# A change to a kernel

A Trainium2 kernel in raw Bass. Each change is traced through the code before it is run; then its result is given, and at the end why.

## The inputs

From the reference program:

~~~python
D_MODEL = 1024
BATCH = 1
SEQ = 512
DEPTH = 1
DEC_BATCH = 8
DEC_SEQ = 4
PAST_LEN = 4096
PAGE_SIZE = 128
HEAD_DIM = 64
MIX_WIDTH = D_MODEL
ML_WIDTH = D_MODEL // 4
ML_HEADS = ML_WIDTH // HEAD_DIM
ML_CHUNK = 64
LRU_WIDTH = D_MODEL // 4
LRU_BLOCKS = LRU_WIDTH // HEAD_DIM
LRU_C = 8.0
CONV_W = 4
NSA_WIDTH = MIX_WIDTH - ML_WIDTH - LRU_WIDTH
NSA_HEADS = NSA_WIDTH // HEAD_DIM
NSA_KV_HEADS = 2
NSA_REP = NSA_HEADS // NSA_KV_HEADS
NSA_KV_WIDTH = NSA_KV_HEADS * HEAD_DIM
CMP_BLK = 32
CMP_HID = 2 * HEAD_DIM
SLC_BLK = 64
N_SEL = 16
WINDOW = 512
WIN_QBLK = 128
SEL_QBLK = 128
FORCE_BONUS = 100.0
XA_HEADS = 4
XA_HEAD_DIM = 128
XA_INNER = XA_HEADS * XA_HEAD_DIM
N_MEM = 256
N_GROUPS = 4
EXP_PER_GROUP = 4
N_EXPERTS = N_GROUPS * EXP_PER_GROUP
EXP_FF = 256
TOP_FINE = 2
EPS = 1e-6
NEG = -1e30
IN_NAMES = ('ml_q', 'ml_k', 'ml_v', 'ml_o', 'ml_i', 'ml_f', 'lru_x', 'lru_g', 'nsa_q', 'k_cmp', 'v_cmp', 'k_slc', 'v_slc', 'k_win', 'v_win', 'nsa_gate')
~~~

The reference program's inputs, by name, type and shape:

~~~text
x_prompt: float32 [1, 512, 1024]
x_sample: float32 [8, 4, 1024]
cache_nsa_kv: float32 [1, 320, 128, 4, 2, 64]
state_nsa_win: float32 [1, 8, 512, 2, 2, 64]
state_mlstm_C: float32 [1, 8, 4, 64, 64]
state_mlstm_n: float32 [1, 8, 4, 64]
state_mlstm_m: float32 [1, 8, 4]
state_rglru_h: float32 [1, 8, 256]
state_rglru_conv: float32 [1, 8, 3, 256]
cache_mem_kv: float32 [1, 8, 256, 2, 4, 128]
page_table: int32 [8, 32]
mem_prompt: float32 [1, 256, 1024]
norm_mix: float32 [1, 1024]
w_in: float32 [1, 1024, 2848]
ml_i_bias: float32 [1, 4]
ml_f_bias: float32 [1, 4]
conv_w: float32 [1, 4, 256]
conv_b: float32 [1, 256]
lru_wa: float32 [1, 4, 64, 64]
lru_ba: float32 [1, 256]
lru_wx: float32 [1, 4, 64, 64]
lru_bx: float32 [1, 256]
lru_lambda: float32 [1, 256]
phi_w1: float32 [1, 2, 2048, 128]
phi_b1: float32 [1, 2, 128]
phi_w2: float32 [1, 2, 128, 64]
cmp_pos: float32 [1, 2, 32, 64]
mix_norm: float32 [1, 1024]
w_out: float32 [1, 1024, 1024]
norm_xa: float32 [1, 1024]
norm_mem: float32 [1, 1024]
xa_wq: float32 [1, 1024, 512]
xa_wkv: float32 [1, 1024, 1024]
xa_wo: float32 [1, 512, 1024]
norm_ffn: float32 [1, 1024]
router_gw: float32 [1, 1024, 4]
router_gb: float32 [1, 4]
router_ew: float32 [1, 1024, 16]
router_eb: float32 [1, 16]
exp_w_gate: float32 [1, 16, 1024, 256]
exp_w_up: float32 [1, 16, 1024, 256]
exp_w_down: float32 [1, 16, 256, 1024]
final_norm: float32 [1024]
~~~

## The kernel

This version passes the check below. Parts that the changes do not touch are left out, as marked.

~~~python
from contextlib import ExitStack
import numpy as np
import concourse.bass as bass
from concourse import mybir
F32 = mybir.dt.float32
I32 = mybir.dt.int32
F32R = mybir.dt.float32r
ALU = mybir.AluOpType
ACT = mybir.ActivationFunctionType
AX = mybir.AxisListType.X
P = 128
D = 1024
KT = D // P
TP = 512
NB, ST = 8, 4
TS = NB * ST
NT = TP + TS
QT = TP // P
HD = 64
MLH = 4
G, REP = 2, 4
PAGE, PAST = 128, 4096
NPB = PAST // PAGE
CT = PAST // 256
NCB = PAST // 32
PCB = TP // 32
WIN = 512
XH, XD, NM = 4, 128, 256
NE, FF = 16, 256
NOV = (2 * NT) // (P + 1)
NSL = NE + NOV
HALF = NT // 2
EPS = 1e-6
NEG = -1e30
RING = 4
# ... lines 36 to 41 left out
CONST = {}
_at = 0
for _name, _n in (("ident", P), ("ones", P), ("headones", P), ("causal", P), ("blocked", P), ("eps", 1),
# ... lines 45 to 48 left out
    if _name == "before":
        NCST = _at
    CONST[_name] = (_at, _n)
# ... lines 52 to 85 left out
    new = np.empty((32, NB, TS))
# ... lines 87 to 106 left out
    past = (slope[:, None] * (np.arange(PAST)[None, :] - qpos[:, None])).astype(np.float32)
# ... lines 108 to 112 left out
class Chain:
    def __init__(self, eng, sem, base=0):
        self.eng, self.sem, self.base, self.n = eng, sem, base, 0
    def step(self, ins):
        self.n += 1
        ins.then_inc(self.sem, 1)
        self.eng.wait_ge(self.sem, self.base + self.n)
class Semaphores:
    def __init__(self, nc):
        self.nc, self.part = nc, []
    def __call__(self, name):
        self.part.append(self.nc.alloc_semaphore(name=name))
        return self.part[-1]
    def keep(self):
        self.part = []
    def end_part(self):
        self.nc.clear_and_free_semaphores(self.part)
        self.part = []
        self.nc.all_engine_barrier()
def build(nc, I, O, K):
    with ExitStack() as ctx:
        sem = Semaphores(nc)
        def sb(name, shape, dt=F32):
            return ctx.enter_context(nc.sbuf_tensor(name, shape, dt))
        bank = [ctx.enter_context(nc.psum_tensor(f"bank{n}", [P, 512], F32)) for n in range(8)]
        gemm_big, gemm_small = bank[0:2], bank[2:4]
        work = bank[4:8]
        cst = sb("cst", [P, NCST])
# ... lines 141 to 143 left out
        yT = sb("yT", [P, KT, NT])
        memtok = sb("memtok", [P, 2, 2 * XH * XD])
        def const(name, rows=P):
            o, n = CONST[name]
            return cst[0:rows, o:o + n]
        ident = const("ident")
# ... lines 150 to 153 left out
        stage, first, dmas = {}, RING, 0
# ... lines 155 to 211 left out
        def act_copy(act, dst, par, n=NT):
# ... lines 213 to 215 left out
        def dve_copy(dve, dst, par, n=NT):
# ... lines 217 to 227 left out
        stdt = sb("stdt", [P, NT])
# ... lines 229 to 287 left out
        def store(eng, dst, src, scattered=False):
            stores[0] += 16
            return eng.dma_start(dst, src, allow_slow_non_contiguous=scattered).then_inc(out_dma, 16)
        QB = sb("QB", [P, NB, 32])
        ksn, kwn = sb("ksn", [P, TS]), sb("kwn", [P, TS])
        vnew = sb("vnew", [TS, 2, P])
        gq = sb("gq", [32, NB, 3])
# ... lines 295 to 313 left out
            turned, turned_out = sem("turned"), sem("turned_out")
# ... lines 315 to 668 left out
                        def step(x, t):
                            return x[:, k, TP:NT].rearrange("p (b t) -> p b t", t=ST)[:, :, t]
# ... lines 671 to 820 left out
                    def scores(n):
                        h, kt = steps[n]
                        k, o = h // 2, HD * (h % 2)
                        if kt == 0:
                            if h:
                                pe.wait_ge(e_ready, QT * h)
                            pe.matmul(work[0][:, 0:TP], const(f"head{h}", MLH), mx[:, 0:TP],
                                      start=True, stop=True).then_inc(mb_ready, 1)
                        if n == 0:
                            pe.wait_ge(samp_w, 1)
                        if n >= 2:
                            pe.wait_ge(w_ready, n - 1)
                        pe.matmul(work[1 + n % 2][:, 0:TP - P * kt], pT[o:o + HD, T_K + k, P * kt:P * kt + P],
                                  pT[o:o + HD, T_Q + k, P * kt:TP], start=True, stop=True).then_inc(s_ready, 1)
# ... lines 835 to 1077 left out
        with ExitStack() as c5:
# ... lines 1079 to 1091 left out
            with nc.Block() as block:
# ... lines 1093 to 1134 left out
                def _(dve):
# ... lines 1136 to 1151 left out
                    for g in range(G):
                        rows = slice(HD * g, HD * g + HD)
                        for r in range(REP):
                            at = 16 * g + ST * r
# ... lines 1156 to 1176 left out
        with ExitStack() as c6:
# ... lines 1178 to 1187 left out
            cs_mm, nchain, c_exp, pc_mm, pc_out = (
                sem(f"nsa_{n}") for n in ("cs_mm", "chain", "c_exp", "pc_mm", "pc_out"))
            s_mm, s_max, p_exp, d_ready, pt_mm, pt_out, pv_mm, y_out, pc_ready = (
# ... lines 1191 to 1193 left out
            with nc.Block() as block:
# ... lines 1195 to 1199 left out
                def _(pe):
                    pe.wait_ge(qz_zero, 1)
                    pe.wait_ge(qz_ready, 1)
                    for qt in range(QT):
                        for r in range(REP):
                            for g in range(G):
                                at = PCB * (REP * qt + r)
# ... lines 1207 to 1216 left out
                    def scores(n):
                        r, br, qt, g = steps6[n]
                        if n >= 4:
                            pe.wait_ge(s_max, n - 3)
                        pe.matmul(work[n % 4][:, 0:P * qt + P], qz[:, g, r, P * qt:P * qt + P],
                                  pT[:, (T_KS, T_KW)[br], 0:P * qt + P],
                                  start=True, stop=True).then_inc(s_mm, 1)
                    def values(n):
                        r, br, qt, g = steps6[n]
# ... lines 1226 to 1241 left out
                    for n, (r, br, qt, g) in enumerate(steps6):
# ... lines 1243 to 1246 left out
                        if n >= 2:
                            pe.wait_ge(pt_out, n - 1)
# ... lines 1249 to 1251 left out
                        mm.then_inc(pt_mm, 1)
# ... lines 1253 to 1256 left out
                def _(act):
# ... lines 1258 to 1265 left out
                    for n, (r, br, qt, g) in enumerate(steps6):
# ... lines 1267 to 1269 left out
                        act.wait_ge(pt_mm, n + 1)
                        if n >= 2:
                            act.wait_ge(pv_mm, n - 1)
                        act.activation(PT[:, n % 2, 0:L], gemm_small[n % 2][:, 0:L], ACT.Copy).then_inc(pt_out, 1)
# ... lines 1274 to 1278 left out
                    act.activation(yT[:, 7, 0:TP], gemm_big[1][:, :], ACT.Copy).then_inc(y_out, 1)
                @block.vector
                def _(dve):
# ... lines 1282 to 1286 left out
                    dve.wait_ge(cs_mm, 2)
# ... lines 1288 to 1293 left out
                    flat = sc[:, :, :, :, :].rearrange("p q g r n -> p (q g r) n")
# ... lines 1295 to 1313 left out
                    def top(n):
                        r, br, qt, g = steps6[n]
                        L = P * qt + P
                        dve.wait_ge(s_mm, n + 1)
                        if n >= 4:
                            dve.wait_ge(pt_mm, n - 3)
# ... lines 1320 to 1335 left out
        with ExitStack() as c7:
            def t7(name, shape, dt=F32):
                return c7.enter_context(nc.sbuf_tensor(name, shape, dt))
            R = 32
            w1 = [t7(f"w1s{kv}", [P, 16, P]) for kv in range(2)]
            w2 = t7("w2s", [P, 3, P])
            both = t7("both", [2 * R, PAST])
            ss, past = both[0:R, :], both[R:2 * R, :]
            sw = t7("sw", [R, WIN])
            sn = t7("sn", [R, 2, TS])
            rawc = t7("rawc", [P, CT // 2, 2, 2, P])
            kv = t7("kv", [P, CT, 2, 2, P])
            rw = t7("rw", [P, 4, 2, P])
            ZT = t7("ZTs", [P, 2, 16, G, NCB])
# ... lines 1350 to 1362 stand in the diff
            c7_const, s_w2z, s_w2 = sem("past_here"), sem("w2s_zero"), sem("phis_here")
            rawc_here = [sem(f"rawc_here{j}") for j in range(CT)]
            raw0_here = [sem(f"raw0_here{j}") for j in range(CT // 2)]
            kv_here = [sem(f"kv_here{j}") for j in range(CT // 2)]
# ... lines 1367 to 1385 stand in the diff
            def page_numbers(eng_type, b, j):
                _, page = nc.values_load_multi_w_load_instructions(
                    pages[0:1, bass.ds(b * NPB + 2 * j, 16)], engines=[eng_type],
                    min_val=0,
                    max_val=I["cache_nsa_kv"].shape[1] - 1)
                return page
            def page_half(eng, dst, page, half, kinds):
                return eng.dma_start(dst[64 * half:64 * half + 64, :, :, :].rearrange("p a c n -> p a (c n)"),
                                    cache[bass.ds(page, 1), :, :, kinds, :].rearrange(
# ... lines 1395 to 1397 left out
            def load_raw(eng, kind, here, b, tiles, turned):
                for j in tiles:
                    if j % 8 == 0:
                        page = page_numbers(kind, b, j)
                    if turned is not None:
                        eng.wait_ge(z_mm, turned + (j + 1))
                        eng.wait_ge(pg_here, 16)
                    for half in range(2):
# ... lines 1406 to 1412 stand in the diff
            def copy_z(copy, eng, b, tiles, who):
                for j in tiles:
                    if COPIER[j] != who:
                        continue
                    eng.wait_ge(z_mm, b * CT + (j + 1))
                    for g in range(G):
                        for a in range(2):
                            ins = copy(ZT[HD * a:HD * a + HD, :, :, g, 8 * j:8 * j + 8],
                                       work[j % 2][HD * g:HD * g + HD, 256 * a:256 * a + 256].rearrange(
                                           "p (v n c) -> p v c n", v=2, c=16))
                    ins.then_inc(z_out[who], 1)
            with nc.Block() as block:
                @block.sync
                def _(sp):
                    sp.dma_start(past[:, :], K["past"]).then_inc(c7_const, 16)
                    sp.wait_ge(s_w2z, 1)
                    load_phi(sp, w1, w2, s_w2)
                    sp.wait_ge(pg_here, 16)
                    def load_kv(b):
                        sp.wait_ge(o_mm, b * NPT_ + 2)
                        sp.dma_start(rw[:, :, :, :], I["state_nsa_win"][0, bass.ds(b, 1)].rearrange(
                            "b (c p) v g d -> p (b c) v (g d)", p=P)).then_inc(rw_here, 16)
# ... lines 1435 to 1441 stand in the diff
                    with sp.Fori(0, NB) as b:
                        load_kv(b)
                @block.gpsimd
                def _(pool):
                    pool.memset(w2[:, :, :], 0.0).then_inc(s_w2z, 1)
                    pool.wait_ge(pg_here, 16)
                    load_raw(pool, POOL, lambda j: rawc_here[j], 0, early, None)
                    load_raw(pool, POOL, lambda j: rawc_here[j], 1, early, 0)
                    with pool.Fori(0, NB - 2) as b:
                        load_raw(pool, POOL, lambda j: rawc_here[j], b + 1, late, b * CT)
                        load_raw(pool, POOL, lambda j: rawc_here[j], b + 2, early, b * CT + CT)
                    load_raw(pool, POOL, lambda j: rawc_here[j], NB - 1, late, (NB - 2) * CT)
# ... lines 1454 to 1464 stand in the diff
                            if j >= 2:
                                copied(pe, b, j - 2)
# ... lines 1467 to 1569 stand in the diff
                                                 work[2][:, 256 * kv_:256 * kv_ + 256], ACT.Gelu_apprx_tanh,
# ... lines 1571 to 1599 stand in the diff
                        act.wait_ge(m_ready, b * 2 + 2)
                        act.activation(sn[:, 0, :], sn[:, 0, :], ACT.Exp, bias=st[:, 4:5], accum_out=st[:, 6:7])\
                            .then_inc(e_ready, 1)
# ... lines 1603 to 1673 stand in the diff
                        dve.tensor_scalar(st[:, 7:8], st[:, 12:13], -1.0, None, ALU.mult).then_inc(m_ready, 1)
                        masked(1)
# ... lines 1676 to 1719 stand in the diff
        NR, NQ = 4 + NE, QT + 1
        rb = ctx.enter_context(nc.sbuf_tensor("rb", [P, NR], F32))
        with ExitStack() as c8:
            nparts = [c8.enter_context(nc.sbuf_tensor(n, [P, KT, NT], F32R)) for n in ("n_high", "n_low")]
# ... lines 1724 to 1737 left out
            with nc.Block() as block:
# ... lines 1739 to 1779 left out
                def _(act):
                    for k in range(KT):
                        act.activation(nT[:, k, :], yT[:, k, :], ACT.Square).then_inc(hsq, 1)
# ... lines 1783 to 1792 left out
                def _(dve):
# ... lines 1794 to 1797 left out
                    dve.reciprocal(hstd[:, :], hstd[:, :]).then_inc(hinv, 1)
                    before = x_cuts[0]
                    for k in range(KT + 2):
                        if k < KT:
                            dve.wait_ge(hspread, k + 1)
                            for i in range(2):
                                half = slice(HALF * i, HALF * i + HALF)
# ... lines 1805 to 1830 left out
            with ExitStack() as c9:
# ... lines 1832 to 1856 left out
                with nc.Block() as block:
# ... lines 1858 to 1869 left out
                    def _(pe):
# ... lines 1871 to 1877 left out
                        def scores(n):
                            h, qt = steps9[n]
                            if n >= 4:
                                pe.wait_ge(xp_exp, n - 3)
                            pe.matmul(work[n % 4][:, 0:NM], qx[:, h, P * qt:P * qt + P], KTx[:, h, :],
                                      start=True, stop=True).then_inc(xs_mm, 1)
                        def values(n):
                            h, qt = steps9[n]
                            if qt == 0 and h >= 2:
                                pe.wait_ge(xo_out, h - 1)
                            pe.wait_ge(xt_out, n + 1)
                            for c in range(2):
                                mm = pe.matmul(gemm_big[h % 2][:, P * qt:P * qt + P],
                                               memtok[:, c, 512 + P * h:512 + P * h + P],
                                               PTx[:, n % 2, P * c:P * c + P], start=(c == 0), stop=(c == 1))
                            mm.then_inc(xv_mm, 1)
# ... lines 1894 to 1912 left out
                        def turn(b):
                            pe.wait_ge(kx_here[b % 2], 16 * (b // 2 + 1))
                            if b:
                                pe.wait_ge(sk_out, 2 * b)
                            for i in range(2):
                                for h in (2 * i, 2 * i + 1):
                                    for c in range(2):
                                        at = NM * (h % 2) + P * c
                                        mm = pe.transpose(work[i][:, at:at + P], kx[:, b % 2, c, P * h:P * h + P], ident)
                                mm.then_inc(sk_mm, 1)
# ... lines 1923 to 2297 left out
                    def turned(n):
                        act.wait_ge(xt_mm, n + 1)
                        act.activation(XT[:, n % 2, 0:4, :], work[0][:, :].rearrange("p (k t) -> p k t", k=4), ACT.Copy)\
                            .then_inc(xt_act, 1)
# ... lines 2302 to 2427 left out
                    def turned(n):
                        dve.wait_ge(xt_mm, n + 1)
                        dve.tensor_copy(XT[:, n % 2, 4:8, :], work[1][:, :].rearrange("p (k t) -> p k t", k=4))\
                            .then_inc(xt_dve, 1)
# ... lines 2432 to 2491 left out
    arrays, ins = {}, {}
# ... lines 2493 to 2495 left out
        ins[name] = nc.dram_tensor(f"in_{name}", a.shape, mybir.dt.from_np(a.dtype), kind="ExternalInput").ap()
# ... lines 2497 to 2502 left out
    for name, shape in _OUTS:
# ... lines 2504 to 2507 left out
~~~

## The check

Each version is built for the chip and then run in the instruction-level simulator with its race detector on. The run must end, and the outputs must be finite and agree with the reference within bounds. A version can fail by a data race, a semaphore race, a deadlock, NaN or inf, wrong values, a read of memory that it has not written, or a refusal by the build. The simulator fills memory that was never written with NaN and refuses most reads of bytes that still belong to an earlier tile.

## Change 1, to the kernel above

~~~diff
--- before.py
+++ after.py
@@ -1350,13 +1350,12 @@
             hid = t7("hids", [P, 2, G, NCB])
             kc = t7("kcs", [P, NCB])
             vc = t7("vcs", [NCB, P])
-            Qb = t7("Qb", [P, R])
             KTb = t7("KTb", [P, 2, 512])
-            PTs = t7("PTs", [P, 2, 512])
+            PTs, PT0 = t7("PTs", [P, 2, 8 * R]), t7("PT0", [P, 3 * R])
             pn = t7("pn", [R, NCB])
             sel = t7("sel", [R, 4, 65])
             top8 = t7("top8", [R, 2, 8])
-            bnb = stdt[0:R, NB * NPB:NB * NPB + TS + 1]
+            bnb = stdt[0:R, NB * NPB:NB * NPB + 1]
             st = t7("st", [R, 18])
             Os = t7("Os", [R, P])
             rawc2 = ring[:, :, :, :].rearrange("p u k n -> p (u k n)").rearrange("p (j a c n) -> p j a c n", a=2, c=2, n=P)
@@ -1367,19 +1366,18 @@
             rw_here = sem("rw_here")
             z_mm, h_mm, h_ready, kc_mm, kc_out = (sem(f"s_{n}") for n in ("z_mm", "h_mm", "h", "kc_mm", "kc_out"))
             z_out = [sem(f"s_z_out{n}") for n in ("a", "v")]
-            qb_ready, cs_mm, pn_exp, pn_sub, pn_ready, imp_mm = (
-                sem(f"s_{n}") for n in ("qb", "cs_mm", "pn_exp", "pn_sub", "pn", "imp_mm"))
+            cs_mm, pn_exp, pn_sub, pn_ready, imp_mm, imp_out = (
+                sem(f"s_{n}") for n in ("cs_mm", "pn_exp", "pn_sub", "pn", "imp_mm", "imp_out"))
             kt_mm, kt_out, sl_mm, sl_out = (
                 sem(f"s_{n}") for n in ("kt_mm", "kt_out", "sl_mm", "sl_out"))
             m_ready, e_ready, pt_mm, pt_out, o_mm, o_ready, ot_mm, chain7 = (
                 sem(f"s_{n}") for n in ("m", "e", "pt_mm", "pt_out", "o_mm", "o", "ot_mm", "chain"))
             NKT = CT // 2 + 1
-            NPT_ = 10
-            CH = 33
+            NPT_ = 6
             def settled(dve):
-                dve.memset(bnb[:, TS:TS + 1], 0.0)
-            def settled_pe(pe, n=0, sem_=None):
-                ins = pe.transpose(work[3][:, 384:512], ident, ident)
+                dve.memset(bnb[:, 0:1], 0.0)
+            def settled_pe(pe, n=0, sem_=None, bank_=gemm_small[1]):
+                ins = pe.transpose(bank_[:, 0:P], ident, ident)
                 if n:
                     ins.then_inc(sem_, n)
             cache = I["cache_nsa_kv"][0].rearrange("n (p a) c g d -> n p a c (g d)", a=2)
@@ -1406,7 +1404,17 @@
                         page_half(eng, raw_slot(j), page[2 * (j % 8) + half], half, slice(0, 2)).then_inc(here(j), 16)
             early, late = range(CT // 2), range(CT // 2, CT)
             SP, POOL = mybir.EngineType.SP, mybir.EngineType.Pool
-            COPIER = [0] * 13 + [1] * 3
+            COPIER = [0, 1, 0, 0, 1, 0, 0, 1, 0, 1, 0, 0, 1, 0, 1, 0]
+            def probs(n):
+                if n == 0:
+                    return [(pn[:, :], vc[:, :], 0, P), (sn[:, 1, :], vnew[:, 1, :], 2, TS), (sn[:, 0, :], vnew[:, 0, :], 1, TS)]
+                if n == 1:
+                    return [(sw[:, P * i:P * i + P], rw[:, i, 1, :], 2, P) for i in range(4)]
+                return [(ss[:, 256 * j + a:256 * j + 256:2], kv[:, j, a, 1, :], 1, P)
+                        for j in range(4 * n - 8, 4 * n - 4) for a in range(2)]
+            def o_at(br):
+                at = P * (0, 2, 1)[br]
+                return work[3][0:R, at:at + P]
             def copied(eng, b, j):
                 who = COPIER[j]
                 eng.wait_ge(z_out[who], b * COPIER.count(who) + (COPIER[:j].count(who) + 1))
@@ -1435,7 +1443,7 @@
                         for j in range(CT):
                             if j % 8 == 0:
                                 page = page_numbers(SP, b, j)
-                            sp.wait_ge(o_mm, b * NPT_ + (3 + j // 2))
+                            sp.wait_ge(o_mm, b * NPT_ + (3 + j // 4))
                             for half in range(2):
                                 page_half(sp, kv[:, j, :, :, :], page[2 * (j % 8) + half], half, slice(2, 4)).then_inc(kv_here[j // 2], 16)
                     load_raw(sp, SP, lambda j: raw0_here[j - CT // 2], 0, late, None)
@@ -1454,11 +1462,11 @@
                 @block.tensor
                 def _(pe):
                     pe.wait_ge(s_w2, 80)
-                    def turn_raw(b, tiles, first=False):
+                    def turn_raw(b, tiles):
                         for j in tiles:
                             if j in early:
                                 pe.wait_ge(rawc_here[j], b * 32 + 32)
-                            elif first:
+                            elif b == 0:
                                 pe.wait_ge(raw0_here[j - CT // 2], 32)
                             else:
                                 pe.wait_ge(rawc_here[j], b * 32)
@@ -1467,103 +1475,127 @@
                             for i in range(4):
                                 mm = pe.transpose(work[j % 2][:, P * i:P * i + P], raw_slot(j)[:, i // 2, i % 2, :], ident)
                             mm.then_inc(z_mm, 1)
-                    settled_pe(pe, NPT_, o_mm)
-                    turn_raw(0, range(CT), True)
-                    def batch(b, more):
+                    def hide(b):
                         for who in range(2):
                             pe.wait_ge(z_out[who], b * COPIER.count(who) + COPIER.count(who))
                         hidden(pe, w1, ZT, NCB, work[2]).then_inc(h_mm, 1)
-                        pe.wait_ge(qb_ready, b + 1)
-                        def keys(n):
-                            if n < CT // 2:
-                                pe.wait_ge(kv_here[n], b * 64 + 64)
-                            else:
-                                pe.wait_ge(rw_here, b * 16 + 16)
-                            if n >= 2:
-                                pe.wait_ge(kt_out, b * NKT + (n - 1))
-                            for i in range(4):
-                                src = kv[:, 2 * n + i // 2, i % 2, 0, :] if n < CT // 2 else rw[:, i, 0, :]
-                                mm = pe.transpose(gemm_small[n % 2][:, P * i:P * i + P], src, ident)
-                            mm.then_inc(kt_mm, 1)
-                        def scores(n):
-                            pe.wait_ge(kt_out, b * NKT + (n + 1))
-                            if n >= 2:
-                                pe.wait_ge(sl_out, b * NKT + (n - 1))
-                            pe.matmul(gemm_big[n % 2][0:R, :], Qb[:, :], KTb[:, n % 2, :],
-                                      start=True, stop=True).then_inc(sl_mm, 1)
-                        keys(0)
-                        keys(1)
+                    def compressed_keys(b):
                         pe.wait_ge(h_ready, b + 1)
+                        if b:
+                            pe.wait_ge(sl_out, b * NKT)
                         for g in range(G):
-                            pe.matmul(work[3][:, 0:NCB], w2[:, g, :], hid[:, 0, g, :], start=(g == 0), stop=(g == 1))
+                            pe.matmul(gemm_big[0][:, 0:NCB], w2[:, g, :], hid[:, 0, g, :], start=(g == 0), stop=(g == 1))
                         for g in range(G):
-                            mm = pe.matmul(work[3][:, P + HD * g:P + HD * g + HD], hid[:, 1, g, :], w2[:, 2, 0:HD],
+                            mm = pe.matmul(gemm_big[0][:, P + HD * g:P + HD * g + HD], hid[:, 1, g, :], w2[:, 2, 0:HD],
                                            start=True, stop=True)
                         mm.then_inc(kc_mm, 1)
-                        scores(0)
+                    def compressed_scores(b):
                         pe.wait_ge(kc_out, b + 1)
-                        pe.matmul(work[2][0:R, 0:NCB], Qb[:, :], kc[:, :], start=True, stop=True)
+                        pe.matmul(gemm_big[1][0:R, 0:NCB], QB[:, b, :], kc[:, :], start=True, stop=True)
                         for i, new in enumerate((ksn, kwn)):
-                            mm = pe.matmul(work[2][0:R, P * (2 + i):P * (2 + i) + TS], Qb[:, :], new[:, :],
+                            mm = pe.matmul(gemm_big[1][0:R, P * (2 + i):P * (2 + i) + TS], QB[:, b, :], new[:, :],
                                            start=True, stop=True)
                         mm.then_inc(cs_mm, 1)
-                        for n in range(1, NKT):
-                            if n + 1 < NKT:
-                                keys(n + 1)
-                            if n == 4:
-                                pe.wait_ge(pn_ready, b + 1)
-                            scores(n)
-                            if n == 4:
-                                pe.matmul(work[2][0:R, P:2 * P], const("grp", R), pn[:, :],
-                                          start=True, stop=True).then_inc(imp_mm, 1)
-                            if more:
-                                turn_raw(b + 1, [n - 1])
+                    def importance(b):
+                        pe.wait_ge(pn_ready, b + 1)
+                        pe.matmul(gemm_big[1][0:R, P:2 * P], const("grp", R), pn[:, :], start=True, stop=True)\
+                            .then_inc(imp_mm, 1)
+                    def keys(b, n):
+                        if n < CT // 2:
+                            pe.wait_ge(kv_here[n], b * 64 + 64)
+                        else:
+                            pe.wait_ge(rw_here, b * 16 + 16)
+                        if n >= 2:
+                            pe.wait_ge(kt_out, b * NKT + n - 1)
+                        elif b:
+                            pe.wait_ge(kt_out, b * NKT)
+                        for i in range(4):
+                            src = kv[:, 2 * n + i // 2, i % 2, 0, :] if n < CT // 2 else rw[:, i, 0, :]
+                            mm = pe.transpose(gemm_small[n % 2][:, P * i:P * i + P], src, ident)
+                        mm.then_inc(kt_mm, 1)
+                    def scores(b, n):
+                        pe.wait_ge(kt_out, b * NKT + n + 1)
+                        if n >= 2:
+                            pe.wait_ge(sl_out, b * NKT + n - 1)
+                        elif n == 0:
+                            pe.wait_ge(imp_out, b + 1)
+                        pe.matmul(gemm_big[n % 2][0:R, :], QB[:, b, :], KTb[:, n % 2, :],
+                                  start=True, stop=True).then_inc(sl_mm, 1)
+                    def turn(b, n):
+                        if n == 2:
+                            pe.wait_ge(e_ready, b * 2 + 2)
+                            settled_pe(pe)
+                        for i, (src, _, _, m) in enumerate(probs(n)):
+                            mm = pe.transpose(work[n % 2][0:m, R * i:R * i + R], src, ident[0:R, 0:R])
+                        mm.then_inc(pt_mm, 1)
+                    def values(b, n):
+                        pe.wait_ge(pt_out, b * NPT_ + n + 1)
+                        for i, (_, val, br, m) in enumerate(probs(n)):
+                            if (n, i) == (0, 2):
+                                continue
+                            left = PT0[0:m, R * i:R * i + R] if n == 0 else PTs[0:m, n % 2, R * i:R * i + R]
+                            if (n, i) == (2, 0):
+                                _, new, _, rows = probs(0)[2]
+                                pe.matmul(o_at(1), PT0[0:rows, 2 * R:3 * R], new, start=True, stop=False)
+                            mm = pe.matmul(o_at(br), left, val, start=(n == 0),
+                                           stop=(n, i) in ((0, 0), (1, 3), (NPT_ - 1, 7)))
+                        mm.then_inc(o_mm, 1)
+                    def turn_out(b):
+                        pe.wait_ge(o_ready, b + 1)
+                        settled_pe(pe, bank_=work[2])
+                        pe.transpose(work[3][:, 3 * P:3 * P + R], Os[:, :], ident[0:R, 0:R]).then_inc(ot_mm, 1)
+                    settled_pe(pe, NPT_, o_mm)
+                    turn_raw(0, range(CT))
+                    hide(0)
+                    compressed_keys(0)
+                    keys(0, 0)
+                    compressed_scores(0)
+                    keys(0, 1)
+                    importance(0)
+                    for b in range(NB):
+                        more = b + 1 < NB
+                        for n in range(NKT):
+                            if 1 <= n and n + 1 < NKT:
+                                keys(b, n + 1)
+                            scores(b, n)
+                            if n == 0 and b:
+                                turn_out(b - 1)
+                            if more and n < CT // 2:
+                                turn_raw(b + 1, [2 * n, 2 * n + 1])
                         if more:
-                            turn_raw(b + 1, range(NKT - 1, CT))
-                        groups7 = [[(pn[:, :], vc[:, :], 0, P)] +
-                                   [(sn[:, i, :], vnew[:, i, :], 1 + i, TS) for i in range(2)]]
-                        groups7 += [[(sw[:, P * i:P * i + P], rw[:, i, 1, :], 2, P) for i in range(4)]]
-                        flat = [(ss[:, 256 * j + a:256 * j + 256:2], kv[:, j, a, 1, :], 1, P)
-                                for j in range(CT) for a in range(2)]
-                        groups7 += [flat[4 * i:4 * i + 4] for i in range(8)]
-                        o_bank = [work[3][0:R, 0:P], gemm_small[0][0:R, 0:P], gemm_small[1][0:R, 0:P]]
-                        opened = set()
-                        def turn(n):
-                            for i, (src, _, _, m) in enumerate(groups7[n]):
-                                mm = pe.transpose(work[n % 2][0:m, P * i:P * i + R], src, ident[0:R, 0:R])
-                            mm.then_inc(pt_mm, 1)
-                        def values(n):
-                            pe.wait_ge(pt_out, b * NPT_ + (n + 1))
-                            for i, (_, val, br, m) in enumerate(groups7[n]):
-                                last = (n, i) in ((0, 0), (1, 3), (9, 3))
-                                mm = pe.matmul(o_bank[br], PTs[0:m, n % 2, P * i:P * i + R], val,
-                                               start=(br not in opened), stop=last)
-                                opened.add(br)
-                            mm.then_inc(o_mm, 1)
-                        if more:
+                            hide(b + 1)
                             copied(pe, b + 1, CT - 2)
                             copied(pe, b + 1, CT - 1)
                         pe.wait_ge(e_ready, b * 2 + 1)
                         settled_pe(pe)
-                        turn(0)
-                        for n in range(1, NPT_):
-                            turn(n)
-                            if n == 1:
-                                pe.wait_ge(e_ready, b * 2 + 2)
-                            values(n - 1)
-                        values(NPT_ - 1)
-                        pe.wait_ge(o_ready, b + 1)
-                        settled_pe(pe)
-                        pe.transpose(work[3][:, 256:256 + R], Os[:, :], ident[0:R, 0:R]).then_inc(ot_mm, 1)
-                    with pe.Fori(0, NB - 1) as b:
-                        batch(b, True)
-                    batch(NB - 1, False)
+                        turn(b, 0)
+                        turn(b, 1)
+                        values(b, 0)
+                        turn(b, 2)
+                        values(b, 1)
+                        if more:
+                            compressed_keys(b + 1)
+                        turn(b, 3)
+                        values(b, 2)
+                        if more:
+                            compressed_scores(b + 1)
+                        turn(b, 4)
+                        values(b, 3)
+                        turn(b, 5)
+                        if more:
+                            importance(b + 1)
+                        values(b, 4)
+                        if more:
+                            keys(b + 1, 0)
+                        values(b, 5)
+                        if more:
+                            keys(b + 1, 1)
+                    turn_out(NB - 1)
                 @block.scalar
                 def _(act):
                     def copy(dst, src):
                         return act.activation(dst, src, ACT.Copy)
-                    copy_z(copy, act, 0, range(CT), 0)
-                    def batch(b, more):
+                    def compressed(b):
                         act.wait_ge(h_mm, b + 1)
                         for kv_ in range(2):
                             ins = act.activation(hid[:, kv_, :, :].rearrange("p g n -> p (g n)"),
@@ -1571,29 +1603,36 @@
                                                  bias=hb[:, kv_:kv_ + 1])
                         ins.then_inc(h_ready, 1)
                         act.wait_ge(kc_mm, b + 1)
-                        act.activation(kc[:, :], work[3][:, 0:NCB], ACT.Copy)
-                        act.activation(vc[:, :], work[3][:, P:2 * P], ACT.Copy).then_inc(kc_out, 1)
-                        def keys_out(n):
-                            act.wait_ge(kt_mm, b * NKT + (n + 1))
-                            if n >= 2:
-                                act.wait_ge(sl_mm, b * NKT + (n - 1))
-                            if n < CT // 2:
-                                dst = KTb[:, n % 2, :].rearrange("q (j p a) -> q j a p", j=2, a=2)
-                                src = gemm_small[n % 2][:, :].rearrange("q (j a p) -> q j a p", j=2, a=2)
-                            else:
-                                dst, src = KTb[:, n % 2, :], gemm_small[n % 2][:, :]
-                            act.activation(dst, src, ACT.Copy).then_inc(kt_out, 1)
-                        keys_out(0)
-                        keys_out(1)
+                        act.activation(kc[:, :], gemm_big[0][:, 0:NCB], ACT.Copy)
+                        if b:
+                            act.wait_ge(o_mm, b * NPT_ + 1)
+                        act.activation(vc[:, :], gemm_big[0][:, P:2 * P], ACT.Copy).then_inc(kc_out, 1)
                         act.wait_ge(pn_sub, b + 1)
                         act.activation(pn[:, :], pn[:, :], ACT.Exp, bias=st[:, 1:2], accum_out=st[:, 2:3])\
                             .then_inc(pn_exp, 1)
-                        for n in range(2, NKT):
-                            keys_out(n)
+                    def keys_out(b, n):
+                        act.wait_ge(kt_mm, b * NKT + n + 1)
+                        if n >= 2:
+                            act.wait_ge(sl_mm, b * NKT + n - 1)
+                        elif b:
+                            act.wait_ge(sl_mm, b * NKT)
+                        if n < CT // 2:
+                            dst = KTb[:, n % 2, :].rearrange("q (j p a) -> q j a p", j=2, a=2)
+                            src = gemm_small[n % 2][:, :].rearrange("q (j a p) -> q j a p", j=2, a=2)
+                        else:
+                            dst, src = KTb[:, n % 2, :], gemm_small[n % 2][:, :]
+                        act.activation(dst, src, ACT.Copy).then_inc(kt_out, 1)
+                    copy_z(copy, act, 0, range(CT), 0)
+                    compressed(0)
+                    keys_out(0, 0)
+                    keys_out(0, 1)
+                    for b in range(NB):
+                        more = b + 1 < NB
+                        for n in range(2, NKT + 1):
                             if more:
-                                copy_z(copy, act, b + 1, [n - 2], 0)
-                        if more:
-                            copy_z(copy, act, b + 1, range(NKT - 2, 13), 0)
+                                copy_z(copy, act, b + 1, [2 * n - 4, 2 * n - 3], 0)
+                            if n < NKT:
+                                keys_out(b, n)
                         act.wait_ge(m_ready, b * 2 + 1)
                         act.activation(sw[:, :], sw[:, :], ACT.Exp, bias=st[:, 7:8], accum_out=st[:, 8:9])
                         act.activation(sn[:, 1, :], sn[:, 1, :], ACT.Exp, bias=st[:, 7:8], accum_out=st[:, 9:10])
@@ -1603,71 +1642,113 @@
                         act.activation(ss[:, :], ss[:, :], ACT.Exp, bias=st[:, 4:5], accum_out=st[:, 5:6])\
                             .then_inc(e_ready, 1)
                         if more:
-                            copy_z(copy, act, b + 1, range(13, CT), 0)
-                    with act.Fori(0, NB - 1) as b:
-                        batch(b, True)
-                    batch(NB - 1, False)
+                            compressed(b + 1)
+                            keys_out(b + 1, 0)
+                            keys_out(b + 1, 1)
                 @block.vector
                 def _(dve):
-                    copy_z(dve.tensor_copy, dve, 0, range(CT), 1)
-                    def batch(b, more):
-                        c = Chain(dve, chain7, b * CH)
-                        dve.tensor_copy(Qb[:, :], QB[:, bass.ds(b, 1), :].rearrange("p a q -> p (a q)"))\
-                            .then_inc(qb_ready, 1)
+                    c = Chain(dve, chain7)
+                    def compressed_scores(b):
                         dve.wait_ge(cs_mm, b + 1)
+                        if b:
+                            dve.wait_ge(pt_mm, b * NPT_ - NPT_ + 1)
                         settled(dve)
-                        c.step(dve.tensor_tensor_reduce(pn[:, :], work[2][0:R, 0:NCB], const("bcmp", R), 1.0, -3e38,
+                        c.step(dve.tensor_tensor_reduce(pn[:, :], gemm_big[1][0:R, 0:NCB], const("bcmp", R), 1.0, -3e38,
                                                         ALU.add, ALU.max, st[:, 0:1]))
                         dve.tensor_scalar(st[:, 1:2], st[:, 0:1], -1.0, None, ALU.mult).then_inc(pn_sub, 1)
-                        c.step(dve.tensor_copy(bnb[:, 0:TS], cst[0:R, bass.ds(b * TS + CONST["bnew"][0], TS)]))
                         settled(dve)
                         for i in range(2):
                             ins = dve.tensor_tensor_reduce(
-                                sn[:, i, :], work[2][0:R, P * (2 + i):P * (2 + i) + TS],
-                                bnb[:, 0:TS], 1.0, -3e38, ALU.add, ALU.max,
+                                sn[:, i, :], gemm_big[1][0:R, P * (2 + i):P * (2 + i) + TS],
+                                const("bnew", R)[:, TS * b:TS * b + TS], 1.0, -3e38, ALU.add, ALU.max,
                                 st[:, 10 + i:11 + i])
                         c.step(ins)
-                        def raw_out(n):
-                            if more:
-                                copy_z(dve.tensor_copy, dve, b + 1, [n - 1], 1)
-                        def masked(half):
-                            part = ss[:, 2048 * half:2048 * half + 2048].rearrange("p (n k) -> p n k", k=64)
-                            settled(dve)
-                            c.step(dve.tensor_tensor_reduce(
-                                part, part, sel[:, 3, 32 * half:32 * half + 32].unsqueeze(2).to_broadcast([R, 32, 64]),
-                                1.0, -3e38, ALU.add, ALU.max, st[:, 16 + half:17 + half]))
-                        def scores_out(n):
-                            dve.wait_ge(sl_mm, b * NKT + (n + 1))
-                            if n < CT // 2:
-                                dst, table = ss[:, 512 * n:512 * n + 512], past[:, 512 * n:512 * n + 512]
-                            else:
-                                dst, table = sw[:, :], const("bwin", R)
-                            dve.tensor_tensor(dst, gemm_big[n % 2][0:R, :], table, ALU.add).then_inc(sl_out, 1)
-                        dve.wait_ge(c7_const, 16)
-                        scores_out(0)
+                    def normalize(b):
                         dve.wait_ge(pn_exp, b + 1)
                         c.step(dve.reciprocal(st[:, 3:4], st[:, 2:3]))
                         dve.tensor_scalar(pn[:, :], pn[:, :], st[:, 3:4], None, ALU.mult).then_inc(pn_ready, 1)
-                        for n in range(1, 5):
-                            scores_out(n)
-                            raw_out(n)
+                    def select(b):
                         dve.wait_ge(imp_mm, b + 1)
-                        two = work[2][0:R, P:2 * P].rearrange("p (n a) -> p n a", a=2)
+                        two = gemm_big[1][0:R, P:2 * P].rearrange("p (n a) -> p n a", a=2)
                         c.step(dve.tensor_copy(sel[:, 3, 0:64], two[:, :, 1]))
-                        c.step(dve.tensor_tensor(sel[:, 0, 0:64], two[:, :, 0], sel[:, 3, 0:64], ALU.add))
+                        dve.tensor_tensor(sel[:, 0, 0:64], two[:, :, 0], sel[:, 3, 0:64], ALU.add).then_inc(imp_out, 1)
+                        dve.wait_ge(imp_out, b + 1)
                         c.step(dve.memset(sel[:, 0, 64:65], 0.0))
                         c.step(dve.tensor_tensor(sel[:, 0, :], sel[:, 0, :], const("bonus", R), ALU.add))
-                        for i in range(2):
-                            settled(dve)
-                            c.step(dve.max(top8[:, i, :], sel[:, i, :]))
-                            settled(dve)
-                            c.step(dve.match_replace(sel[:, i + 1, :], top8[:, i, :], sel[:, i, :], -3e38))
+                    def select_top(i):
+                        settled(dve)
+                        c.step(dve.max(top8[:, i, :], sel[:, i, :]))
+                        settled(dve)
+                        c.step(dve.match_replace(sel[:, i + 1, :], top8[:, i, :], sel[:, i, :], -3e38))
+                    def select_mask():
                         c.step(dve.tensor_scalar(sel[:, 3, :], sel[:, 2, :], -1e38, NEG, ALU.is_gt, ALU.mult))
-                        for n in range(5, NKT):
-                            scores_out(n)
-                            raw_out(n)
-                            if n == 6:
+                    def masked(half):
+                        part = ss[:, 2048 * half:2048 * half + 2048].rearrange("p (n k) -> p n k", k=64)
+                        settled(dve)
+                        c.step(dve.tensor_tensor_reduce(
+                            part, part, sel[:, 3, 32 * half:32 * half + 32].unsqueeze(2).to_broadcast([R, 32, 64]),
+                            1.0, -3e38, ALU.add, ALU.max, st[:, 16 + half:17 + half]))
+                    def scores_out(b, n):
+                        dve.wait_ge(sl_mm, b * NKT + n + 1)
+                        if b and n == 0:
+                            dve.wait_ge(pt_mm, b * NPT_)
+                        if n < CT // 2:
+                            dst, table = ss[:, 512 * n:512 * n + 512], past[:, 512 * n:512 * n + 512]
+                        else:
+                            dst, table = sw[:, :], const("bwin", R)
+                        dve.tensor_tensor(dst, gemm_big[n % 2][0:R, :], table, ALU.add).then_inc(sl_out, 1)
+                    def turned(b, n):
+                        dve.wait_ge(pt_mm, b * NPT_ + n + 1)
+                        if n == 0:
+                            if b:
+                                dve.wait_ge(o_mm, b * NPT_ + 3)
+                            dve.tensor_copy(PT0[:, 0:R], work[0][:, 0:R])
+                            dve.tensor_copy(PT0[0:TS, R:3 * R], work[0][0:TS, R:3 * R]).then_inc(pt_out, 1)
+                        else:
+                            k = R * len(probs(n))
+                            if b or n >= 3:
+                                dve.wait_ge(o_mm, (b + 1) * NPT_ + n - 1)
+                            dve.tensor_copy(PTs[:, n % 2, 0:k], work[n % 2][:, 0:k]).then_inc(pt_out, 1)
+                    def scales(b):
+                        dve.wait_ge(e_ready, b * 2 + 2)
+                        c.step(dve.tensor_tensor(st[:, 5:6], st[:, 5:6], st[:, 6:7], ALU.add))
+                        c.step(dve.tensor_tensor(st[:, 8:9], st[:, 8:9], st[:, 9:10], ALU.add))
+                        c.step(dve.reciprocal(st[:, 5:6], st[:, 5:6]))
+                        c.step(dve.reciprocal(st[:, 8:9], st[:, 8:9]))
+                        c.step(dve.tensor_tensor(st[:, 5:6], st[:, 5:6], gq[:, b, 1:2], ALU.mult))
+                        c.step(dve.tensor_tensor(st[:, 8:9], st[:, 8:9], gq[:, b, 2:3], ALU.mult))
+                    def merge(b):
+                        dve.wait_ge(o_mm, b * NPT_ + 2 * NPT_)
+                        c.step(dve.tensor_scalar(Os[:, :], o_at(0), gq[:, b, 0:1], None, ALU.mult))
+                        c.step(dve.scalar_tensor_tensor(out=Os[:, :], in0=o_at(1), scalar=st[:, 5:6],
+                                                        in1=Os[:, :], op0=ALU.mult, op1=ALU.add))
+                        dve.scalar_tensor_tensor(out=Os[:, :], in0=o_at(2), scalar=st[:, 8:9],
+                                                 in1=Os[:, :], op0=ALU.mult, op1=ALU.add).then_inc(o_ready, 1)
+                    def place(b):
+                        dve.wait_ge(ot_mm, b + 1)
+                        for g in range(G):
+                            rows = slice(HD * g, HD * g + HD)
+                            dve.tensor_copy(
+                                yT[rows, 4:8, TP + b * ST:TP + b * ST + ST],
+                                work[3][rows, 3 * P + 16 * g:3 * P + 16 * g + 16].rearrange("p (r t) -> p r t", r=REP))
+                    copy_z(dve.tensor_copy, dve, 0, range(CT), 1)
+                    compressed_scores(0)
+                    normalize(0)
+                    select(0)
+                    select_top(0)
+                    select_top(1)
+                    select_mask()
+                    dve.wait_ge(c7_const, 16)
+                    for b in range(NB):
+                        more = b + 1 < NB
+                        for n in range(NKT):
+                            scores_out(b, n)
+                            if n == 1 and b:
+                                place(b - 1)
+                            if n == 4:
                                 masked(0)
+                            if more and n < CT // 2:
+                                copy_z(dve.tensor_copy, dve, b + 1, [2 * n, 2 * n + 1], 1)
                         dve.wait_ge(sl_out, b * NKT + NKT)
                         c.step(dve.tensor_reduce(st[:, 12:13], sw[:, :], AX, ALU.max))
                         c.step(dve.tensor_tensor(st[:, 12:13], st[:, 12:13], st[:, 11:12], ALU.max))
@@ -1676,44 +1757,24 @@
                         c.step(dve.tensor_tensor(st[:, 13:14], st[:, 16:17], st[:, 17:18], ALU.max))
                         c.step(dve.tensor_tensor(st[:, 13:14], st[:, 13:14], st[:, 10:11], ALU.max))
                         dve.tensor_scalar(st[:, 4:5], st[:, 13:14], -1.0, None, ALU.mult).then_inc(m_ready, 1)
+                        scales(b)
+                        turned(b, 0)
+                        turned(b, 1)
+                        turned(b, 2)
                         if more:
-                            copy_z(dve.tensor_copy, dve, b + 1, range(NKT - 1, CT), 1)
-                        for n in range(NPT_):
-                            dve.wait_ge(pt_mm, b * NPT_ + (n + 1))
-                            k, m = (3, TS) if n == 0 else (4, P)
-                            src = work[n % 2][:, :].rearrange("p (k c) -> p k c", k=4)
-                            dst = PTs[:, n % 2, :].rearrange("p (k c) -> p k c", k=4)
-                            if n == 0:
-                                dve.tensor_copy(dst[:, 0, 0:R], src[:, 0, 0:R])
-                                dve.tensor_copy(dst[0:TS, 1:3, 0:R], src[0:TS, 1:3, 0:R]).then_inc(pt_out, 1)
-                            else:
-                                dve.tensor_copy(dst[:, :, 0:R], src[:, :, 0:R]).then_inc(pt_out, 1)
-                        c.step(dve.tensor_tensor(st[:, 5:6], st[:, 5:6], st[:, 6:7], ALU.add))
-                        c.step(dve.tensor_tensor(st[:, 8:9], st[:, 8:9], st[:, 9:10], ALU.add))
-                        dve.reciprocal(st[:, 5:6], st[:, 5:6])
-                        c.step(dve.reciprocal(st[:, 8:9], st[:, 8:9]))
-                        gates = gq[:, bass.ds(b, 1), :].rearrange("p a c -> p (a c)")
-                        c.step(dve.tensor_copy(st[:, 13:16], gates))
-                        dve.tensor_tensor(st[:, 5:6], st[:, 5:6], st[:, 14:15], ALU.mult)
-                        c.step(dve.tensor_tensor(st[:, 8:9], st[:, 8:9], st[:, 15:16], ALU.mult))
-                        dve.wait_ge(o_mm, b * NPT_ + 2 * NPT_)
-                        c.step(dve.tensor_scalar(Os[:, :], work[3][0:R, 0:P], st[:, 13:14], None, ALU.mult))
-                        c.step(dve.scalar_tensor_tensor(out=Os[:, :], in0=gemm_small[0][0:R, 0:P], scalar=st[:, 5:6],
-                                                        in1=Os[:, :], op0=ALU.mult, op1=ALU.add))
-                        dve.scalar_tensor_tensor(out=Os[:, :], in0=gemm_small[1][0:R, 0:P], scalar=st[:, 8:9],
-                                                 in1=Os[:, :], op0=ALU.mult, op1=ALU.add).then_inc(o_ready, 1)
-                        dve.wait_ge(ot_mm, b + 1)
-                        for g in range(G):
-                            rows = slice(HD * g, HD * g + HD)
-                            dve.tensor_copy(
-                                yT[rows, 4:8, bass.ds(b * ST + TP, ST)],
-                                work[3][rows, 256 + 16 * g:272 + 16 * g].rearrange("p (r t) -> p r t", r=REP))
-                        assert c.n <= CH
-                        while c.n < CH:
-                            c.step(dve.tensor_copy(st[:, 0:1], st[:, 1:2]))
-                    with dve.Fori(0, NB - 1) as b:
-                        batch(b, True)
-                    batch(NB - 1, False)
+                            compressed_scores(b + 1)
+                        turned(b, 3)
+                        turned(b, 4)
+                        if more:
+                            normalize(b + 1)
+                        turned(b, 5)
+                        if more:
+                            select(b + 1)
+                            select_top(0)
+                            select_top(1)
+                            select_mask()
+                        merge(b)
+                    place(NB - 1)
         sem.end_part()
         def tile_of(x, it, u):
             return x[:, bass.ds(it * RING + u, 1), :].rearrange("p a n -> p (a n)")
~~~

### Trace

1. The diff, in order.
 - Buffers: `Qb` goes. `PTs` becomes [P,2,256] and `PT0` [P,96] is new. `bnb` shrinks to one column.
 - Semaphores: `qb_ready` goes and `imp_out` is new. `NPT_` goes from 10 to 6. `settled_pe` moves from `work[3]` to `gemm_small[1]` or `work[2]`.
 - Helpers: `COPIER` is spread, and `probs` and `o_at` are new (three branches in `work[3]`).
 - SP: the kv wait becomes `3 + j // 4`.
 - PE: static loop over b. Compressed work uses `gemm_big`, and batch b+1 work is interleaved with the values of b.
 - ACT: `compressed` and `keys_out` are split, and `vc` gains an `o_mm` wait.
 - DVE: static loop and one chain with base 0. `masked(0)` moves from n==6 to n==4, and merge and place are deferred.

2. Are the `o_mm` counts right? The opening transpose adds 6, so values(b,n) brings the count to 6+6b+n+1. Tile kv j is last read by values(b-1, 2+j//4), at 6b+3+j//4, exactly the SP wait. `rw` is last read by values(b-1,1), at 6b+2, also exact. At b=0, j=15 waits for 6, which the opening supplies.

3. Is `PTs` or `PT0` overwritten early? `turned(b,n)` with n>=3 waits for 6(b+1)+n-1, which is values(b,n-2). For b=1, n=1 it waits for 12, which is values(0,5). `PT0` waits for 6b+3, which is values(b-1,2), the reader of columns 2R:3R. Eight turns of 32 columns fill 256 exactly. These close.

4. Three groups share `work[3]`, quadrant 0. The Trainium skill's PSUM page says a first matmul clears the bits of the whole bank and quadrant. Does a start kill an open group? Branch 0 starts and stops at (0,0). Branch 2 starts at (0,1) and stops at (1,3). Branch 1 starts with the extra matmul before (2,0) and stops at (5,7). No two are open together. The transpose in `turn_out` goes to columns 384:416 after `o_ready`. No group is damaged.

5. `gemm_big` reuse. `compressed_keys(b+1)` waits `sl_out` for 9(b+1), all scores evacuated. `compressed_scores` waits `kc_out`. `importance` waits `pn_ready`, which follows a stepped DVE read of the bank. `scores(b,0)` waits `imp_out`, and scores(b,1) follows it on PE. `select` reads both halves of the pair before `imp_out`. This closes.

6. `gemm_small`, `work` and operands. Key transposes of b+1 wait `kt_out` 9(b+1), and `keys_out` waits `sl_mm` 9(b+1). `hide` waits every copy of b+1. turn(b,2) follows values(b,0), hence `pt_out`. `turn_out` puts its filler in `work[2]`, whose Gelu read was waited for through `h_ready`. `vc` waits for 6b+1 as written with its own b, which is values(b-1,0). `pn` and `sn` wait for turn(b-1,0) through `b * NPT_ - NPT_ + 1`. `COPIER` counts are 10 and 6, and every consumer uses `count`.

7. Deadlock, first trip.
 - PE after turn(0,2): values(0,1), `compressed_keys(1)`, turn 3, values(0,2), `compressed_scores(1)`.
 - DVE after `turned(0,2)`: `compressed_scores(1)`, which needs only `pt_out` 3 from DVE beforehand. ACT supplies `kc_out` after `o_mm` 7.
 - DVE then gives `turned` 3 and 4 and `normalize(1)`, where ACT has `pn_exp`. `importance(1)` runs before values 4, and `turned(0,5)` needs `o_mm` 10, which is values(0,3).
 - keys(1,0) needs kv tiles 0 and 1, released at `o_mm` 9.
 - `merge(0)` needs 12, and `turn_out(0)` comes after scores(1,0), whose `imp_out` is already given.
 A middle trip adds constants. The last trip skips the `more` work and ends in `turn_out(7)` and `place(7)`. No cycle.

8. DVE same-engine reads. `scales` steps each operation, and `merge` steps each `Os` write before its next read. `select` waits `imp_out` before reading `sel[:, 0]`. The reduction of `sw` follows `dve.wait_ge(sl_out, b * NKT + NKT)`.

9. `masked(0)` at n==4 reads and rewrites `ss[:, 0:2048]`, the output of scores_out 0, 1, 2 and 3. Which wait shows that scores_out(b,3) has finished? The last DVE wait before it is `sl_mm` ≥ 9b+5, met by scores(b,4). That matmul waited for `sl_out` ≥ 9b+4-1 = 9b+3, which covers scores_out 0, 1 and 2 only. In the old place, n==6, the chain gave `sl_out` ≥ 9b+5, covering 3.

10. Does another path cover scores_out(b,3)? At b=0 the DVE copy of raw tile 7 follows it, but the next consumer of that copy is turn_raw for tile 9, which PE issues after scores(b,4). turn_raw for tiles 6 and 7 waits on copies 4 and 5; copy 4 follows scores_out(b,2) and copy 5 is ACT's. `keys(b,5)` waits `kt_out` from ACT, whose keys_out(4) waited for `sl_mm` 9b+3. None covers it. At b=7 there are no copies at all. `settled(dve)` increments nothing, and the following `c.step` waits only after the masked instruction.

11. How heavy is that? The Trainium skill's VectorE page says the drain does not make a same-engine read after write safe, and that a semaphore or one intervening DVE operation removes the stale read. Here scores_out(b,4) and the memset intervene, so values would probably be right. A detector that orders accesses by semaphores still sees `ss[:, 1536:2048]` written by one DVE instruction and read by another with nothing between them. Whether it credits intervening operations is not shown.

12. New operands. `QB[:, b, :]` is [128,32] and fits the [128,512] keys. `const("bnew", R)` is sliced where the old dynamic slice read. `merge` takes one PSUM tensor. SBUF use shrinks: `PT0` adds 384 bytes, while `Qb` and half of `PTs` go. These are legal.

13. Weighing. Slot counts, bank groups and the wait cycle all close. The one open access is `masked(0)` against scores_out(b,3), met in the first batch on every schedule since no semaphore path covers it. The forecast is a reported race on `ss`; the main doubt is whether the detector accepts in-order DVE execution with other instructions between.

Verdict before the run: it fails with a data race (chance of passing: 45 in 100).

### Result

The version failed with a data race.

~~~text
RaceCondition: Single-core race (core 0)
READ(both) without proper synchronization with prior op WRITE(both) which is DVE instruction #784, but this READ is only synchronized with DVE instructions through #783.
Prior Instruction I-9373 : DVE TensorTensor wait:S[s_sl_mm]>=4 out=[dt.float32@both_set+1536:[[4096, 32], [1, 512]]] in=[dt.float32@bank1_set:[[512, 32], [1, 512]], dt.float32@both_set+132608:[[4096, 32], [1, 512]]] op=AluOpType.add  update:S[s_sl_out]++1
Current Instruction I-9382 : DVE TENSOR_TENSOR_REDUCE_ADD_MAX out=[dt.float32@both_set:[[4096, 32], [1, 2048]], dt.float32@st_set+16:[[18, 32], [1, 1]]] in=[dt.float32@both_set:[[4096, 32], [1, 2048]], dt.float32@sel_set+195:[[260, 32], [1, 32], [0, 64]], -300000000000000000000000000000000000000, 1] isa_opcode=175 verify=True op_name=TENSOR_TENSOR_REDUCE_ADD_MAX rd1_en=True subdim=0 shape=CustomDveShape.STT imm2=0.0 row=1 perf_max=0 stateful=False 
~~~

## Trying a fix

Step 9 found it. I-9373, `sl_mm` >= 4, is `scores_out(0, 3)`, DVE #784, writing `both` from element 1536; I-9382 is `masked(0)`, reading elements 0 to 2047 while synchronized only through #783. It needs a wait on the DVE's own `sl_out`.

~~~diff
--- before.py
+++ after.py
@@ -1747,4 +1747,5 @@
                                 place(b - 1)
                             if n == 4:
+                                dve.wait_ge(sl_out, b * NKT + 5)
                                 masked(0)
                             if more and n < CT // 2:
~~~

After `scores_out(b, 4)` the count of `sl_out` reaches 9b+5, so the wait covers all five writes, the fourth among them, in every batch. Both writes are issued before the wait and need nothing behind it, so no deadlock arises, and no buffer or increment changes. `masked(1)` already follows the wait for 9b+9. The main doubt is a second fault that the first one hid in the interleaved batches. Chance of passing: 82 in 100.

The patched version passed the check.

The run confirms that the added wait closes the reported race and that nothing else stops this version; it was not run on a chip. "Both writes" in the forecast should read all five. The patch adds slightly more order than needed: 9b+5 also waits for `scores_out(b, 4)`, which `masked(0)` does not read; 9b+4 would be enough. By the code, `masked(0)` at n==5 would also do.

## Why change 1 failed

The rule behind the message: a DVE read needs a wait that covers the earlier DVE write of the same bytes, or an explicit drain between them, and queue order does not count. At n==6, `sl_mm` ≥ 9b+7 implied `sl_out` ≥ 9b+5, which protected these lines in the passing kernel. On the chip, the Trainium skill's VectorE page reports that one intervening DVE operation removed the stale read, and at least two intervene here, so only the checker probably objects.

The trace in hindsight. Step 9 decided it.

One step is false. Step 10 says "`keys(b,5)` waits `kt_out` from ACT, whose keys_out(4) waited for `sl_mm` 9b+3". The wait in `keys(b, 5)` is `b * NKT + n - 1` = 9b+4, met by `keys_out(b, 3)`, which waited `sl_mm` 9b+2. `keys_out(b, 4)` is what `scores(b, 4)` waits for, at `kt_out` 9b+5. Neither waits on `scores_out(b, 3)`, so the conclusion holds.

The first result settles step 11's doubt, left as a guess: the detector gives no credit for intervening DVE operations. The patched version passed, which agrees with the other steps' finding that counts, banks and waits close.

To carry over. When a consumer moves earlier in a pipelined loop, recount which producer completions its last wait really implies. With two alternating banks, the matmul for step n proves only that the evacuations up to n-2 finished, even when producer and consumer share the DVE queue.
